# A change to a kernel

A Trainium2 kernel in raw Bass. Each change is traced through the code before it is run; then its result is given, and at the end why.

## The inputs

From the reference program:

~~~python
D_MODEL = 1024
BATCH = 1
SEQ = 512
DEPTH = 2
HEAD_DIM = 64
A_Q_HEADS = 8
A_KV_HEADS = 2
WINDOW = 128
ROPE_DIM = HEAD_DIM // 4
ROPE_THETA = 500000.0
B_HEADS = 4
B_DK = 64
B_DV = 64
C_HEADS = 4
C_DK = 64
C_DV = 64
CONV_WIDTH = 4
CHUNK = 64
D_FF = -(-8 * D_MODEL // (3 * 256)) * 256
D_MIX = A_Q_HEADS * HEAD_DIM + B_HEADS * B_DV + C_HEADS * C_DV
C_CONV_CH = C_HEADS * (2 * C_DK + C_DV)
IN_SIZES = (A_Q_HEADS * HEAD_DIM, A_KV_HEADS * HEAD_DIM, A_KV_HEADS * HEAD_DIM,
            B_HEADS * B_DK, B_HEADS * B_DK, B_HEADS * B_DV, B_HEADS * B_DV,
            C_CONV_CH, C_HEADS * C_DV, C_HEADS, C_HEADS)
D_IN = sum(IN_SIZES)
NORM_EPS = 1e-6
GRID_W = 64
CTX_LEN = 256
A_HEADS = 8
A_HEAD_DIM = 64
ROPE_THETA_2 = 10000.0
Q_BLOCK = 128
B_HEAD_DIM = 128
B_CHUNK = 128
B_CONV = 3
POOL_WINDOWS = (2, 4, 8, 16)
POOL_GROUP = D_MODEL // 4
N_EXPERTS = 16
EC_FACTOR = 2
D_EXPERT = 1024
A_Q = A_HEADS * A_HEAD_DIM
A_KV = A_KV_HEADS * A_HEAD_DIM
def setup_inputs(seed=0):
    out = dict(first_inputs(seed))
    for name, value in second_inputs(seed + 1).items():
        if name != "x":
            out[name + "_2"] = value
    return out
def setup_inputs(seed=0):
    import zlib
    import numpy as np
    out = dict(_drawn_inputs(seed))
    spreads = {}
    factors = {'attn_q_norm': 8.0,
     'attn_k_norm': 8.0,
     'attn_sinks': 8.0,
     'hgrn_out_norm': 5.556,
     'gdn_out_norm': 7.043,
     'ctx_2': 3.091,
     'g_norm1_2': 8.0,
     'g_norm2_2': 6.673,
     'g_qnorm_2': 8.0,
     'g_knorm_2': 8.0,
     'g_hnorm_2': 8.0,
     'g_final_2': 2.965}
    for name, (base, spread) in spreads.items():
        noise = np.random.default_rng([zlib.crc32(name.encode()), seed]).standard_normal(out[name].shape)
        drawn = base * np.exp(spread * noise) if base else spread * noise
        out[name] = __import__('jax').numpy.asarray(drawn.astype(out[name].dtype))
    for name, factor in factors.items():
        out[name] = (out[name] * factor).astype(out[name].dtype)
    return out
~~~

## The kernel

This version passes the check below. Parts that the changes do not touch are left out, as marked.

~~~python
from contextlib import ExitStack
import numpy as np
import concourse.bass as bass
from concourse import mybir
ALU = mybir.AluOpType
ACT = mybir.ActivationFunctionType
F32 = mybir.dt.float32
I32 = mybir.dt.int32
F32R = mybir.dt.float32r
AX = mybir.AxisListType
P = 128
D = 1024
KB = D // P
T = 512
NT = T // P
TC = 256
# ... lines 17 to 19 left out
E = 16
# ... lines 21 to 26 left out
NEG = -1e30
POOLS = (2, 4, 8, 16)
CTX_BLOCKS = (4, 5, 10, 11, 12, 13, 14, 15, 16, 17, 22)
M_BACK = (1, 0, 5, 4, 3, 2)
# ... lines 31 to 43 left out
def constants():
    i = np.arange(P)
    row, col = i[:, None], i[None, :]
# ... lines 47 to 57 left out
    for m in range(P):
        base, d = m // 64 * 64, m % 64
# ... lines 60 to 76 left out
    first = {}
# ... lines 78 to 95 left out
        lo, hi = w // 2, w - 1 - w // 2
# ... lines 97 to 99 left out
def packed(tables):
    at, n = {}, 0
    for name, a in tables.items():
        at[name] = (n, n + a.shape[1])
# ... lines 104 to 109 left out
def rows(v):
# ... lines 111 to 143 left out
        self.weights, self.layer, self.v, self.cond, self.to = weights, layer, v, cond, to
        self.bias = f"ada_b{layer}" if weights == "ada_w" else f"b_mod{layer}"
PLANS = {
# ... lines 147 to 161 left out
SIGNALS = {
# ... lines 163 to 210 left out
    "gu": "TensorE: a block of gate, then of up", "ff_exp": "ScalarE: silu(gate)", "ff": "VectorE: silu(gate) up",
    "down": "TensorE: a block of the output", "down_x": "VectorE: added to x",
    "ctx_in": "DMA: the context and the layer's tables", "pool_in": "DMA: the pooling tables",
    "lin_c": "TensorE: a block of the context's projection", "proj_c": "ScalarE: in SBUF",
# ... lines 215 to 225 stand in the diff
    "r_sub": "VectorE: less their maxima", "r_exp": "ScalarE: exponentials",
    "r_tok": "TensorE: h by tokens, half a tile", "r_tok_sb": "ScalarE: in SBUF", "r_aff": "VectorE: affinities",
    "r_affT": "TensorE: turned", "r_affT_sb": "ScalarE: in SBUF", "r_thr": "VectorE: each expert's 64th largest",
    "r_thr_rows": "TensorE: on all partitions", "r_thr_sb": "ScalarE: in SBUF", "r_marks": "VectorE: marks to be counted",
    "r_count": "TensorE: their running counts", "r_pg": "VectorE: a tile's gates by slot", "r_pgT": "TensorE: turned",
    "r_pgT_sb": "ScalarE: in SBUF", "x_sel": "TensorE: a pair's tokens", "x_sel_sb": "ScalarE: in SBUF",
    "e_gate": "TensorE: a pair's gates", "e_up": "TensorE: its ups", "e_exp": "ScalarE: silu(gate)",
    "e_act": "VectorE: silu(gate) up", "aT": "TensorE: turned", "aT_sb": "ScalarE: in SBUF",
    "e_down": "TensorE: a pair's output", "y_sb": "ScalarE: in SBUF", "pooled": "VectorE: a pooled group",
}
# ... lines 236 to 248 stand in the diff
    general, first_t, even_t, pool_t = (packed(t)[1] for t in constants())
    with ExitStack() as ctx:
        sizes = {"ring": RING * PANEL, "consts": general["freq"][1], "stage_tables": pool_t["count16"][1],
                 "params": par["final"][1], "x": KB * T, "h": KB * T, "mix": KB * T, "proj": 23 * T, "work": 15 * T,
# ... lines 253 to 260 left out
        proj_all, work, small = (plain[n] for n in ("proj", "work", "small"))
        proj = proj_all[:, :].rearrange("p (k t) -> p k t", k=23)
        ps = ctx.enter_context(nc.psum_tensor("ps", [P, 8, 512], F32))
        sem = {name: ctx.enter_context(nc.semaphore(name)) for name in SIGNALS if name not in TAKES}
        sem |= {name: sem[other] for name, other in TAKES.items()}
# ... lines 266 to 268 left out
        def table(where, name):
            return stage_tables[:, where[name][0]:where[name][1]]
# ... lines 271 to 273 left out
        def cut(buffer, start, size, **shape):
            v = buffer[:, start:start + size]
            if not shape:
                return v
            names_ = " ".join(shape)
            return v.rearrange(f"p ({names_}) -> p {names_}", **shape)
# ... lines 280 to 282 left out
        stats = small[:, 192:640]
        mixflat = mix.rearrange("p k t -> p (k t)")
        creps = [cut(mixflat, at, KB * 32, k=KB, r=32) for at in (3072, 3328)]
        mod_rows = cut(mixflat, 3584, 512, b=2, n=256)
        creps_late, mod_rows_late = cut(proj_all, 10240, KB * 32, k=KB, r=32), cut(proj_all, 10496, 512, b=2, n=256)
        hflat = h.rearrange("p k t -> p (k t)")
# ... lines 289 to 294 stand in the diff
        sq, rstd = two(work, 1024), two(work, 2048)
        sq_mix, sq_proj, sq_work = (cut(v, at, KB * T, k=KB, t=T) for v, at in ((proj_all, 4096), (proj_all, 0), (work, 0)))
        cos_t, sin_t = work[:, 0:T], work[:, T:2 * T]
# ... lines 298 to 321 left out
        g_al = (cut(proj_all, 3072, 1024, g=16, t=64), cut(hbuf, 2048, 1024, g=16, t=64))
        g_eg = two(proj_all, 1024)
        g_s = cut(work, 7168, 256, b=2, e=P)
        g_rhs, g_vnew, g_stmp = work[:, 7424:7680], work[:, 6144:6400], cut(work, 6400, 256, b=2, e=P)
# ... lines 326 to 334 left out
        def ctx_proj(i):
            if 2 <= i < 8:
                return work[:, 6144 + (i - 2) * TC:6144 + (i - 1) * TC]
            if i in (1, 10):
                return {1: proj_all[:, 22 * T:22 * T + TC], 10: proj_all[:, 5 * T:5 * T + TC]}[i]
            at = even_t["mask_b"][1] + {0: 0, 8: 1, 9: 2}[i] * TC
            return stage_tables[:, at:at + TC]
# ... lines 342 to 355 stand in the diff
        h_tok, sel = cut(mixflat, 0, 4096, n=4, f=D), cut(work, 0, 4096, n=4, c=D)
        r_pg, x_sel, e_act = work[:, 6144:7168], cut(work, 4096, 1024, k=KB, c=P), work[:, 5120:6144]
        r_pgT, y_store = cut(hbuf, 0, 4096, i=8, t=T), cut(proj_all, 0, 8192, i=8, d=D)
# ... lines 359 to 451 left out
        def ff_high(k):
            if 4 <= k < 20:
                return (mix if k < 12 else h)[:, (k - 4) % 8, :]
            at = {0: 4096, 1: 4608, 2: 0, 3: 512, 20: 3072, 21: 3584}[k]
            return work[:, at:at + T]
        def even_block(s):
            n, at, width = even_blocks[s]
# ... lines 459 to 466 left out
        def make_link(eng, name):
            count = [0]
            def link(ins):
                count[0] += 1
                ins.then_inc(sem[name], 1)
                eng.wait_ge(sem[name], count[0])
# ... lines 473 to 475 left out
        def _(sp):
            for n, (src, k, width) in enumerate(panels):
# ... lines 478 to 485 left out
                sp.dma_start(slot(n), src).then_inc(slot_in[seat[n]], 16)
# ... lines 487 to 489 left out
        def _(pe):
            due = Due(sem)
            at, free, splits = [0], [0], [0]
            def mm(o, lhsT, rhs, start, stop, signal=None, **kw):
                i = pe.matmul(o, lhsT, rhs, start=start, stop=stop, **kw)
                if signal:
                    i.then_inc(sem[signal], 1)
                elif free[0]:
                    i.then_inc(sem["panel_used"], free[0])
                    free[0] = 0
# ... lines 500 to 503 left out
            def turn(o, i, signal=None, n=P):
                t = pe.transpose(o, i, ident[0:n, 0:n])
                if signal:
                    t.then_inc(sem[signal], 1)
# ... lines 508 to 517 left out
            def modulation(name):
                plan = PLANS[name]
# ... lines 520 to 535 left out
            def mod_columns(i):
                pe.wait_ge(*due("mod_sb"))
                if i >= 2:
                    pe.wait_ge(*due("mod_ready"))
# ... lines 540 to 546 left out
            def late_vector(plan, i):
                if i >= 2:
                    pe.wait_ge(*due("mod_ready"))
# ... lines 550 to 582 left out
            def project_in():
                def sums(n):
# ... lines 585 to 651 left out
            def mod_panels(plan, i, first, bank, reread=()):
                vec = plan[i]
                if first == 0 and i in reread:
                    pe.wait_ge(*due("mod_ready"))
                for j in (first, first + 1):
                    w = panel()
                    for k in (2 * j, 2 * j + 1):
                        for g in range(4):
                            mm(ps[32 * g:32 * g + 32, bank, 0:256], creps[vec.cond][:, k, :],
                               w[:, k % 2, g * 256:g * 256 + 256],
                               k == 0, k == KB - 1, "mod_row" if k == KB - 1 and g == 3 else None)
                    free[0] += 1
            def mod_turn(i, bank):
                pe.wait_ge(*due("mod_sb"))
                for j in range(2):
                    turn(ps[:, bank, 256 + j * P:384 + j * P], mod_rows[:, i % 2, j * P:j * P + P], "mod_tr" if j else None)
# ... lines 668 to 724 left out
            def hgrn(l):
                chunk_turns(proj[:, 10:12, :], 2, 4, "b_v")
                for n in range(len(LEVELS) + 1):
# ... lines 728 to 735 left out
                    for pair in range(2):
                        for c in range(NT):
                            for j in range(1 if n == 1 else 2):
                                lo = c * P + 64 * j
                                at = lo + 64 if n == 1 else lo
# ... lines 741 to 771 left out
            def delta(l):
# ... lines 773 to 819 left out
                for g in range(16):
                    for r in (lower, upper):
                        t = pe.matmul(at_block(r, 0, g), g_Yc[r, g, :], ident[r, r], start=True, stop=True)
                        if g % 8 == 7 and r is upper:
                            t.then_inc(sem["g_t"], 1)
                mod_turn(4, 4)
                pe.wait_ge(*due("g_t_sb", 2))
                for n in range(len(LEVELS) - 2):
                    for half in range(2):
                        pe.wait_ge(*due("g_al"))
# ... lines 830 to 832 left out
                    if n == 0:
                        pe.wait_ge(*due("gn"))
                        pe.wait_ge(*due("mod_ready"))
# ... lines 836 to 853 left out
                for c in range(NT):
# ... lines 855 to 858 left out
                    pe.wait_ge(*due("g_rhs"))
# ... lines 860 to 911 left out
            def project_even():
                plan = PLANS["even"]
                n_c, w, held = 0, None, False
                def sums(n):
# ... lines 916 to 923 left out
                for i, b in enumerate(EVEN_ORDER):
# ... lines 925 to 953 left out
                    if i == 13:
                        pe.wait_ge(*due("mod_ready", 2))
# ... lines 956 to 959 left out
                        for j in range(6):
                            src = ctx_proj(10)[0:16, j * P:j * P + P] if j < 2 else proj[0:16, 4, (j - 2) * P:(j - 1) * P]
# ... lines 962 to 964 left out
                    if i == EVEN_HEADS + 2:
                        pe.wait_ge(*due("m_raw"))
# ... lines 967 to 973 left out
            def attention():
# ... lines 975 to 977 left out
                for j in range(6):
                    src = ctx_proj(1)[:, j * P:j * P + P] if j < 2 else proj[:, 5, (j - 2) * P:(j - 1) * P]
                    turn(ps[:, 4 + j // 4, j % 4 * P:j % 4 * P + P], src, "vt" if j == 5 else None)
                pe.wait_ge(*due("krep_sb", 4))
                pe.wait_ge(*due("vt_sb"))
                def unit(i):
                    return i // 8 * 2 + i % 2, i % 8 // 2
                def scores(i):
# ... lines 986 to 990 left out
                def turns(i):
                    bank = 4 + i % 2 * 2
# ... lines 993 to 1009 left out
                tiles = 8 * NT
                scores(0)
                scores(1)
                for i in range(tiles):
# ... lines 1014 to 1018 left out
                    if i > 2 and i % 2:
                        pe.wait_ge(*due("e_out", 2 if i == 27 else 1))
# ... lines 1021 to 1023 left out
                output(tiles // 2 - 1)
                pe.wait_ge(*due("e_recip"))
                recip_rows((2, 3))
                due("e_out")
# ... lines 1028 to 1034 stand in the diff
                            pe.wait_ge(*due("m_tok_sb"))
                        for b in range(4):
                            blk = (6 if what == 0 else 2) + b
                            full = (14 if what == 0 else 10) + b
                            src = ctx_proj(blk)[:, j * P:j * P + P] if j < 2 else proj[:, full, (j - 2) * P:(j - 1) * P]
                            turn(ps[:, j % 4 if what == 0 else (j + 2) % 4, b * P:b * P + P], src, "m_tok" if b == 3 else None)
                due("m_tok_sb", 4)
                pe.wait_ge(*due("cond"))
                vector(0, 4)
                pe.wait_ge(*due("m_lf"))
# ... lines 1045 to 1103 stand in the diff
            def experts(l):
                router = par[f"router{l}"][0]
                for k in range(KB):
                    pe.wait_ge(*due("h"))
# ... lines 1108 to 1110 left out
                pe.wait_ge(*due("r_raw_sb"))
# ... lines 1112 to 1260 left out
        def _(act):
# ... lines 1262 to 1267 left out
            def to(signal, ins):
                ins.then_inc(sem[signal], 1)
# ... lines 1270 to 1311 left out
            def split_block(s):
                src, hi = even_block(s)
# ... lines 1314 to 1418 left out
            def row_out(i, bank):
                act.wait_ge(*due("mod_row"))
                to("mod_sb", f(mod_rows[:, i % 2, :], ps[:, bank, 0:256], ACT.Copy))
# ... lines 1422 to 1425 left out
            def hgrn():
                act.wait_ge(*due("b_v"))
                to("b_v_sb", f(b_vt, ps[:, 4:6, :].rearrange("p b (c f) -> p (b c) f", c=2), ACT.Copy))
                for n in range(len(LEVELS)):
                    act.wait_ge(*due("b_diff"))
# ... lines 1431 to 1436 left out
                act.wait_ge(*due("b_qd"))
# ... lines 1438 to 1445 left out
                act.wait_ge(*due("b_kdT"))
# ... lines 1447 to 1449 left out
            def delta(l):
                act.wait_ge(*due("g_gates"))
# ... lines 1452 to 1461 left out
                act.wait_ge(*due("g_v"))
# ... lines 1463 to 1478 left out
                act.wait_ge(*due("g_diff"))
# ... lines 1480 to 1571 left out
            def project_even():
# ... lines 1573 to 1579 left out
                for i, b in enumerate(EVEN_ORDER):
# ... lines 1581 to 1605 left out
                    if i == 14:
                        act.wait_ge(*due("m_gates"))
# ... lines 1608 to 1631 left out
            def attention():
                for i in range(4):
                    act.wait_ge(*due("krep"))
                    g, c = i // 2, i % 2
                    dst = e_krep[:, g, 0:TC] if c else e_krep[:, g, TC:TC + T]
# ... lines 1637 to 1646 left out
                for i in range(8 * NT):
# ... lines 1648 to 1650 left out
                    bank = 4 + i % 2 * 2
                    f(e_probT[:, i % 2, 0:4, :], ps[:, bank, :].rearrange("p (j q) -> p j q", j=4), ACT.Copy)
                    to("probT_sb", f(e_probT[:, i % 2, 4:6, :], ps[:, bank + 1, 0:256].rearrange("p (j q) -> p j q", j=2),
                                     ACT.Copy))
            def mlstm():
                conditions("moe")
# ... lines 1657 to 1663 stand in the diff
                to("m_ln", f(m_b, m_b, ACT.Ln, bias=1.0))
                act.wait_ge(*due("m_b"))
# ... lines 1666 to 1686 stand in the diff
                split_panel()
                split_mix(0, 4)
            def experts(l):
                act.wait_ge(*due("r_logits"))
                to("r_raw_sb", f(r_raw, ps[:, 0, 0:P], ACT.Copy))
                act.wait_ge(*due("r_sub"))
# ... lines 1693 to 1696 left out
                for i in range(8):
                    n, half = i // 2, i % 2
                    act.wait_ge(*due("r_tok"))
# ... lines 1700 to 1745 left out
            act.dma_start(stage_tables[:, 0:first_t["band0"][1]], a["first"]).then_inc(sem["const_in"], 16)
# ... lines 1747 to 1767 left out
            act.dma_start(stage_tables[:, 0:even_t["mask_b"][1]], a["even"]).then_inc(sem["ctx_in"], 16)
# ... lines 1769 to 1796 left out
        def _(dve):
            due = Due(sem)
            link = make_link(dve, "dve_step")
            tt, ts, stt = dve.tensor_tensor, dve.tensor_scalar, dve.scalar_tensor_tensor
            def to(signal, ins):
                ins.then_inc(sem[signal], 1)
# ... lines 1803 to 1808 left out
            def conditions(name):
# ... lines 1810 to 1813 left out
                at = 0
# ... lines 1815 to 1821 left out
            def mod_column(plan, n, late=False):
                vec = plan[n]
                dve.wait_ge(*due("mod_tr"))
                at = (6 + n % 2, 256) if late else (2 + n % 2, 0)
                turned = ps[:, at[0], at[1]:at[1] + 256].rearrange("p (j r) -> p j r", j=2)
# ... lines 1827 to 1831 left out
                if n == len(plan) - 1:
                    dve.wait_ge(*due("mod_ready", len(plan)))
# ... lines 1834 to 1872 left out
            def windows(l):
                to("krep_pad", dve.memset(krep[:, :, 0:P], 0.0))
                def maxima(hd):
# ... lines 1876 to 1883 left out
                def normalise(hd):
                    o = 24 * (hd % 2)
                    dve.wait_ge(*due("w_att"))
# ... lines 1887 to 1911 left out
            def columns_out(plan, i, bank):
                vec = plan[i]
                dve.wait_ge(*due("mod_tr"))
                turned = ps[:, bank, 256:512].rearrange("p (j g r) -> p g j r", j=2, g=4)
                for w, dst in enumerate(vec.to):
                    ins = tt(mod[:, dst, vec.v, :].rearrange("p (g j) -> p g j", j=2), turned[:, :, :, 16 * w],
                             param(vec.bias)[:, vec.v * KB:vec.v * KB + KB].rearrange("p (g j) -> p g j", j=2), ALU.add)
                to("mod_ready", ins)
            def coefficients(l):
                dve.wait_ge(*due("mod_ready", 6))
# ... lines 1922 to 2054 left out
            def delta(l):
# ... lines 2056 to 2090 left out
                dve.wait_ge(*due("g_decay"))
# ... lines 2092 to 2095 left out
                for half in range(2):
                    dve.wait_ge(*due("g_score", 2))
# ... lines 2098 to 2100 left out
                for hd in range(H1):
                    dve.wait_ge(*due("g_score"))
# ... lines 2103 to 2145 left out
                for c in range(NT):
                    dve.wait_ge(*due("g_r"))
# ... lines 2148 to 2215 left out
            def attention():
                def maxima(i):
# ... lines 2218 to 2222 left out
                def outputs(pair):
                    b, n = pair // NT, pair % NT
                    dve.wait_ge(*due("e_att"))
                    to("e_out", dve.tensor_copy(mix[:, b, n * P:n * P + P], ps[:, 7, 256:384]))
                def reciprocals(lo, hi):
                    to("e_recip", dve.reciprocal(e_den[:, lo:hi], e_den[:, lo:hi]))
                tiles = 8 * NT
# ... lines 2230 to 2242 left out
                for b in range(4):
                    if b == 0:
                        dve.wait_ge(*due("e_out", tiles // 2 + 1))
                    if b == 2:
                        outputs(tiles // 2 - 1)
                        dve.wait_ge(*due("e_out"))
                    dve.wait_ge(*due("e_rows"))
                    link(tt(mix[:, b, :], mix[:, b, :], ps[:, b, :], ALU.mult))
                due("probT", 2)
            def lower_block(s):
                src, hi = even_block(s)
# ... lines 2254 to 2272 left out
            def project_even():
                plan = PLANS["even"]
                scale = float(np.float32(P ** -0.5))
# ... lines 2276 to 2321 left out
            def mlstm():
                plan = PLANS["moe"]
                conditions("moe")
                dve.wait_ge(*due("m_raw"))
                raw = m_raw.rearrange("p (j d g h) -> p j d g h", j=6, d=2, g=2)
                bias = param("b_gate").rearrange("p (d g h) -> p d g h", d=2, g=2)
                for d in range(2):
                    for g, dst in ((0, m_ig), (1, m_lf)):
                        i = tt(dst[:, d, :].rearrange("p (j h) -> p j h", j=6), raw[:, :, d, g, :],
                               bias[:, d:d + 1, g, :].to_broadcast([P, 6, 4]), ALU.add)
# ... lines 2332 to 2421 stand in the diff
                for hd in range(4):
                    dve.wait_ge(*due("m_hT"))
                    i = stt(out=mix[:, 4 + hd, :], in0=ps[:, 2 + hd, :], scalar=param("hnorm", hd), in1=g[:, hd, :],
                            op0=ALU.mult, op1=ALU.mult)
                link(i)
            def experts(gate, l):
# ... lines 2428 to 2430 left out
                dve.wait_ge(*due("r_turned"))
# ... lines 2432 to 2439 left out
                for i in range(CAP // 8):
                    src, dst = r_affT[0:E, i % 2, :], r_affT[0:E, (i + 1) % 2, :]
# ... lines 2442 to 2446 left out
                def each(v):
# ... lines 2448 to 2593 left out
~~~

## The check

Each version is built for the chip and then run in the instruction-level simulator with its race detector on. The run must end, and the outputs must be finite and agree with the reference within bounds. A version can fail by a data race, a semaphore race, a deadlock, NaN or inf, wrong values, a read of memory that it has not written, or a refusal by the build. The simulator fills memory that was never written with NaN and refuses most reads of bytes that still belong to an earlier tile.

## Change 1, to the kernel above

~~~diff
--- before.py
+++ after.py
@@ -215,11 +215,13 @@
     "m_gates": "TensorE: gates by tokens", "m_raw": "ScalarE: in SBUF", "m_tok": "TensorE: a tile of v or k by tokens",
     "m_tok_sb": "ScalarE: in SBUF", "m_sp": "VectorE: gates with bias", "m_ln": "ScalarE: log(1 + exp(-|f|))",
     "m_lf": "VectorE: log forget gates", "m_b": "TensorE: their sums", "m_b_sb": "ScalarE: in SBUF",
-    "m_a": "VectorE: input gates less the sums", "m_rows": "TensorE: a step's row of them, on all partitions",
+    "m_a": "VectorE: input gates less the sums", "m_turned": "TensorE: log weights by rows, or back",
+    "m_cm": "VectorE: running maxima over a tile", "m_prevs": "VectorE: the maximum before each tile", "m_M": "VectorE: a token's maximum, negated",
+    "m_rows": "TensorE: a step's masked maxima, on all partitions",
     "m_cols": "VectorE: a step's exponents", "m_ws": "ScalarE: weights of keys and of the state",
-    "m_log": "VectorE: log weights", "m_exp": "ScalarE: weights", "m_qk": "TensorE: q k", "m_w": "VectorE: weighted scores",
-    "m_wT": "TensorE: turned", "m_wT_sb": "ScalarE: in SBUF", "m_inter": "TensorE: q against the state",
-    "m_num": "TensorE: scores against v", "m_kw": "VectorE: weighted keys", "m_ds": "TensorE: what a step adds",
+    "m_exp": "ScalarE: weights", "m_qk": "TensorE: q k", "m_w": "VectorE: weighted scores",
+    "m_wi": "ScalarE: it, weighted", "m_inter": "TensorE: q against the state",
+    "m_num": "TensorE: scores against v", "m_kw": "ScalarE: weighted keys", "m_ds": "TensorE: what a step adds",
     "m_state": "VectorE: the state after a step", "m_ss": "VectorE: sums of squares", "m_rs": "ScalarE: reciprocal roots",
     "m_h": "VectorE: normalised output", "m_hT": "TensorE: a head of it by features",
     "r_logits": "TensorE: router logits by experts", "r_raw_sb": "ScalarE: in SBUF", "r_turned": "TensorE: logits by tokens",
@@ -236,13 +238,13 @@
 TAKES = {
     "b_far": "b_v", "b_far_sb": "b_v_sb", "b_spread": "b_v_sb",
     "gated": "b_z",
-    "e_recip": "e_out", "e_att": "g_r", "e_rows": "g_r", "m_sp": "b_z", "m_cols": "b_f", "m_log": "b_diff", "m_ss": "b_qd", "r_sub": "g_diff",
+    "e_recip": "e_out", "e_att": "g_r", "e_rows": "g_r", "m_sp": "b_z", "m_cols": "b_f", "m_ss": "b_qd", "r_sub": "g_diff",
     "m_raw": "b_ez", "m_ln": "b_lf", "m_b_sb": "g_gates_sb", "m_ws": "b_decay", "m_exp": "g_decay", "hi": "g_decay",
     "m_rs": "g_kdf", "r_exp": "g_ln", "r_affT_sb": "g_cols", "r_thr_sb": "g_k_sb", "e_exp": "ff_exp",
-    "m_gates": "g_gates", "m_tok": "b_v", "m_b": "b_kdT", "m_wT": "g_t", "r_tok": "g_v",
+    "m_gates": "g_gates", "m_tok": "b_v", "m_b": "b_kdT", "m_rows": "g_t", "m_inter": "g_t", "m_cm": "m_a", "m_prevs": "m_a", "m_M": "m_a", "m_wi": "m_kw", "r_tok": "g_v",
     "r_affT": "g_cum", "r_thr_rows": "g_k", "half_used": "g_k", "x_sel": "g_vn",
-    "r_raw_sb": "vt_sb", "r_turned": "b_score", "m_rows": "b_score", "m_ds": "b_ds", "m_qk": "g_r", "w_att": "g_r", "m_inter": "g_brows", "m_num": "g_score",
-    "m_w": "g_rhs", "m_kw": "g_al",
+    "r_raw_sb": "vt_sb", "r_turned": "b_score", "m_turned": "b_score", "m_ds": "b_ds", "m_qk": "g_r", "w_att": "g_r", "m_num": "g_score",
+    "m_w": "g_rhs",
 }
 def build(nc, args, out, par):
     a = args
@@ -289,6 +291,13 @@
         ones, ident, halves = const("ones"), const("ident"), const("halves")
         def two(buffer, at):
             return cut(buffer, at, 2 * T, b=2, t=T)
+        def m_cell(base, i):
+            return ps[:, base + i // 3, i % 3 * (P + 1):(i % 3 + 1) * (P + 1)]
+        def m_parts(base, v):
+            whole = v.rearrange("p i e -> p (i e)")
+            six, two_ = 6 * (P + 1), 8 * (P + 1)
+            return ((ps[:, base:base + 2, 0:six // 2], whole[:, 0:six].rearrange("p (b f) -> p b f", b=2)),
+                    (ps[:, base + 2, 0:two_ - six], whole[:, six:two_]))
         def four(buffer, at):
             return cut(buffer, at, 4 * T, h=4, t=T)
         hbuf = h.rearrange("p k t -> p (k t)")
@@ -342,14 +351,17 @@
         e_krep, e_vtok = cut(hbuf, 0, 1536, g=2, t=768), cut(hbuf, 1536, 768, j=6, f=P)
         e_prob, e_probT = cut(work, 0, 1536, i=2, k=768), cut(work, 1536, 1536, i=2, j=6, q=P)
         e_den = stats[:, 64:96]
-        m_kt, m_vt = cut(hbuf, 0, 3072, j=6, f=T), cut(work, 0, 3072, j=6, f=T)
-        m_wT, m_z = cut(hbuf, 3072, 1024, i=8, t=P), cut(work, 3072, 1024, i=8, e=P)
-        m_h = cut(work, 4096, 2048, j=4, f=T)
-        m_wt_raw, m_kw, m_tmp = (cut(proj_all, 1024 * i, 1024, i=8, t=P) for i in range(3))
+        m_kt, m_vt = cut(hbuf, 0, 3072, j=6, f=T), cut(work, 0, 6 * 516, j=6, h=4, e=P + 1)
+        m_z, m_h = cut(work, 3096, 8 * (P + 1), i=8, e=P + 1), cut(work, 4128, 2048, j=4, f=T)
+        m_wT = [cut(proj_all, at, 1024, i=8, t=P) for at in (0, 2048)]
+        m_tmp = [cut(buffer, at, 8 * (P + 1), i=8, e=P + 1) for buffer, at in ((proj_all, 7168), (work, 6176))]
+        m_kw = [cut(proj_all, at, 1024, i=8, t=P) for at in (1024, 7168)]
+        m_max, m_negM = [hbuf[0:64, at:at + 256] for at in (3072, 3328)], hbuf[0:64, 3584:3712]
         m_raw = stats[:, 336:432]
-        m_ig, m_lf, m_b, m_a, m_tot = (cut(stats, 96 + 48 * i, 48, d=2, n=24) for i in range(5))
-        (m_n, m_prev, m_M, m_end, m_neg, m_wi, m_floor, m_ws, m_dec, m_rs, m_rm, m_am, m_u, m_v) = (
-            stats[:, 336 + 8 * i:344 + 8 * i] for i in range(14))
+        m_a, m_prev = (cut(stats, at, 64, d=2, n=32) for at in (0, 336))
+        m_ig, m_lf, m_b, m_ws, m_tot = (cut(stats, 96 + 48 * i, 48, d=2, n=24) for i in range(5))
+        m_end, m_dec, m_floor, m_wi = m_ig, m_lf, m_b, cut(stats, 400, 48, d=2, n=24)
+        m_u, m_prev_rows, m_max_rows = stats[:, 64:72], stats[0:64, 88:89], stats[0:64, 89:90]
         r_aff, r_gt, r_eq, r_sel, r_slot, r_tmp = (cut(stats, 64 * i, 64, n=4, e=E) for i in range(6))
         r_top, r_need, r_max, r_thr = stats[:, 384:392], stats[:, 392:408], stats[:, 408:412], stats[:, 412:428]
         r_affT, r_thr_rows, r_raw = two(work, 6144), work[:, 7168:7296], work[:, 7296:7424]
@@ -1028,7 +1040,21 @@
             def mlstm():
                 def vector(i, bank):
                     for first in (0, 2):
-                        mod_panels(PLANS["moe"], i, first, bank, (3, 4))
+                        mod_panels(PLANS["moe"], i, first, bank, (2, 3))
+                def adds(step):
+                    tiles = (step, M_BACK[step])
+                    for i in range(8):
+                        mm(m_cell(2, i), m_kw[step == 1][:, i, :], m_vt[:, tiles[i // 4], i % 4, :], True, True,
+                           "m_ds" if i == 7 else None)
+                def log_rows(step):
+                    tiles = (step, M_BACK[step])
+                    for d, mask in enumerate(("mask_b", "mask_f")):
+                        mm(ps[:, d, :].rearrange("p (h t) -> p h t", h=4), ident,
+                           table(even_t, mask).unsqueeze(1).to_broadcast([P, 4, P]), True, False)
+                        for hd in range(4):
+                            row = 32 * d + 4 * tiles[d] + hd
+                            mm(ps[:, d, hd * P:hd * P + P], ident[0:64, row:row + 1].to_broadcast([64, P]), m_negM,
+                               False, hd == 3, "m_rows" if d and hd == 3 else None)
                 for what in range(2):
                     for j in range(6):
                         if what or j >= 4:
@@ -1045,59 +1071,54 @@
                 for d, which in enumerate(("upto", "from")):
                     mm(ps[:, 6, d * 32:d * 32 + 24], const(which), m_lf[:, d, :], True, True)
                     mm(ps[:, 6, 64 + d * 32:64 + d * 32 + 24], ones, m_lf[:, d, :], True, True, "m_b" if d else None)
+                vector(1, 5)
                 pe.wait_ge(*due("m_a"))
-                for step in range(6):
+                turn(ps[0:64, 7, 0:P], m_a.rearrange("p d n -> p (d n)"), "m_turned")
+                mod_turn(0, 4)
+                mod_turn(1, 5)
+                pe.wait_ge(*due("m_cm"))
+                mm(ps[:, 7, P:P + 64], m_max_rows.to_broadcast([64, P]), ident[0:64, 0:64], True, True, "m_turned")
+                vector(2, 0)
+                pe.wait_ge(*due("m_prevs"))
+                turn(ps[0:64, 6, 192:192 + P], m_prev.rearrange("p d n -> p (d n)"), "m_turned")
+                pe.wait_ge(*due("m_M"))
+                turn(ps[:, 7, 320:384], m_negM, "m_turned", 64)
+                pe.wait_ge(*due("m_kw"))
+                adds(0)
+                mod_turn(2, 0)
+                vector(3, 1)
+                pe.wait_ge(*due("m_kw"))
+                pe.wait_ge(*due("m_state"))
+                adds(1)
+                mod_turn(3, 1)
+                pe.wait_ge(*due("mod_ready", 2))
+                log_rows(2)
+                for step in range(2, 6):
                     tiles = (step, M_BACK[step])
-                    if step:
-                        pe.wait_ge(*due("m_state"))
+                    pe.wait_ge(*due("m_state"))
                     for i in range(8):
-                        col = m_a[:, i // 4, tiles[i // 4] * 4 + i % 4:tiles[i // 4] * 4 + i % 4 + 1]
-                        mm(ps[:, i // 4, i % 4 * P:i % 4 * P + P], col.to_broadcast([P, P]), ident, True, True,
-                           "m_rows" if i == 7 else None)
-                    if step < 2:
-                        vector(1 + 2 * step, 5 - step)
-                        mod_turn(2 * step, 4 + 2 * step)
-                    if step == 2:
-                        pe.wait_ge(*due("mod_ready"))
-                    if step >= 2:
-                        for i in range(8):
-                            t0 = (tiles[i // 4] - 2) * P
-                            mm(ps[:, 2 + i // 4, i % 4 * P:i % 4 * P + P], proj[:, 6 + i % 4, t0:t0 + P],
-                               proj[:, 10 + i % 4, t0:t0 + P], True, True, "m_qk" if i == 7 else None)
-                        for i in range(8):
-                            t0 = (tiles[i // 4] - 2) * P
-                            mm(ps[:, 6 + i // 4, i % 4 * P:i % 4 * P + P], proj[:, 6 + i % 4, t0:t0 + P], m_z[:, i, :],
-                               True, True)
-                        if step == 2:
-                            mod_turn(4, 5)
-                            pe.wait_ge(*due("mod_ready"))
-                        pe.wait_ge(*due("m_w"))
-                        for i in range(8):
-                            turn(ps[:, i // 4, i % 4 * P:i % 4 * P + P], m_wt_raw[:, i, :], "m_wT" if i == 7 else None)
-                        for i in range(8):
-                            t0 = (tiles[i // 4] - 2) * P
-                            mm(ps[:, 2, i:i + 1], proj[:, 6 + i % 4, t0:t0 + P], m_n[:, i:i + 1], True, True,
-                               "m_inter" if i == 7 else None)
-                        pe.wait_ge(*due("m_wT_sb"))
-                        if step == 2:
-                            pe.wait_ge(*due("mod_ready"))
-                        for i in range(8):
-                            mm(ps[:, 4 + i // 4, i % 4 * P:i % 4 * P + P], m_wT[:, i, :],
-                               m_vt[:, tiles[i // 4], i % 4 * P:i % 4 * P + P], True, True, "m_num" if i == 7 else None)
+                        t0 = (tiles[i // 4] - 2) * P
+                        mm(m_cell(2, i), proj[:, 6 + i % 4, t0:t0 + P], m_z[:, i, :], True, True, "m_inter" if i == 7 else None)
+                    pe.wait_ge(*due("m_exp"))
+                    for i in range(8):
+                        t0 = (tiles[i // 4] - 2) * P
+                        mm(ps[:, i // 4, i % 4 * P:i % 4 * P + P], proj[:, 10 + i % 4, t0:t0 + P],
+                           proj[:, 6 + i % 4, t0:t0 + P], True, True, "m_qk" if i == 7 else None)
                     if step < 5:
-                        pe.wait_ge(*due("m_kw"))
-                        for i in range(8):
-                            mm(ps[:, i // 4, i % 4 * P:i % 4 * P + P], m_kw[:, i, :],
-                               m_vt[:, tiles[i // 4], i % 4 * P:i % 4 * P + P], True, True)
-                        for i in range(8):
-                            mm(ps[:, 3, i:i + 1], m_kw[:, i, :], ones[:, 0:1], True, True, "m_ds" if i == 7 else None)
-                        if step < 2:
-                            vector(2 + 2 * step, 6 - step)
-                            mod_turn(1 + 2 * step, 5 - step)
-                vector(5, 0)
-                mod_turn(5, 0)
+                        pe.wait_ge(*due("m_wi", 2))
+                        adds(step)
+                    pe.wait_ge(*due("m_w"))
+                    if step < 5:
+                        log_rows(step + 1)
+                    for i in range(8):
+                        mm(m_cell(5, i), m_wT[step % 2][:, i, :], m_vt[:, tiles[i // 4], i % 4, :], True, True,
+                           "m_num" if i == 7 else None)
+                due("m_wi")
+                for i in (4, 5):
+                    vector(i, i - 4)
+                    mod_turn(i, i - 4)
                 pe.wait_ge(*due("m_h"))
-                due("mod_ready")
+                due("mod_ready", 2)
                 for hd in range(4):
                     for j in range(4):
                         turn(ps[:, 2 + hd, j * P:j * P + P], m_h[:, j, hd * P:hd * P + P], "m_hT" if j == 3 else None)
@@ -1657,7 +1678,9 @@
                 for what in range(2):
                     for j in range(6):
                         act.wait_ge(*due("m_tok"))
-                        to("m_tok_sb", f((m_kt if what else m_vt)[:, j, :], ps[:, j % 4 if what == 0 else (j + 2) % 4, :], ACT.Copy))
+                        src = ps[:, j % 4 if what == 0 else (j + 2) % 4, :]
+                        to("m_tok_sb", f(m_kt[:, j, :], src, ACT.Copy) if what else
+                           f(m_vt[:, j, :, 0:P], src.rearrange("p (h e) -> p h e", h=4), ACT.Copy))
                 act.wait_ge(*due("m_sp"))
                 link(f(m_b, m_lf, ACT.Abs))
                 link(f(m_b, m_b, ACT.Exp, scale=-1.0))
@@ -1666,21 +1689,38 @@
                 link(f(m_b, ps[:, 6, 0:64].rearrange("p (d n) -> p d n", d=2)[:, :, 0:24], ACT.Copy))
                 to("m_b_sb", f(m_tot, ps[:, 6, 64:128].rearrange("p (d n) -> p d n", d=2)[:, :, 0:24], ACT.Copy))
                 row_out(0, 4)
-                for step in range(6):
-                    act.wait_ge(*due("m_cols"))
-                    link(f(m_ws, m_ws, ACT.Exp))
-                    to("m_ws", f(m_dec, m_dec, ACT.Exp))
-                    if step < 2:
-                        row_out(1 + 2 * step, 5 - step)
-                        row_out(2 + 2 * step, 6 - step)
-                    if step >= 2:
-                        link(f(m_wi, m_wi, ACT.Exp))
-                        link(f(m_floor, m_floor, ACT.Exp, scale=-1.0))
-                        act.wait_ge(*due("m_log"))
-                        to("m_exp", f(m_wt_raw, m_wt_raw, ACT.Exp))
-                        act.wait_ge(*due("m_wT"))
-                        to("m_wT_sb", f(m_wT, ps[:, 0:2, :].rearrange("p b (i t) -> p (b i) t", i=4), ACT.Copy))
-                row_out(5, 0)
+                row_out(1, 5)
+                def columns_of(step):
+                    return [(i, i // 4, 4 * (step, M_BACK[step])[i // 4] + i % 4) for i in range(8)]
+                def weighted_keys(step):
+                    tiles = (step, M_BACK[step])
+                    for i, d, n in columns_of(step):
+                        ins = f(m_kw[step == 1][:, i, :], m_kt[:, tiles[d], i % 4 * P:i % 4 * P + P], ACT.Copy,
+                                scale=m_ws[:, d, n:n + 1])
+                    to("m_kw", ins)
+                act.wait_ge(*due("m_cols"))
+                link(f(m_ws, m_ws, ACT.Exp))
+                to("m_ws", f(m_dec, m_dec, ACT.Exp))
+                weighted_keys(0)
+                row_out(2, 0)
+                weighted_keys(1)
+                act.wait_ge(*due("m_cols"))
+                link(f(m_floor, m_floor, ACT.Exp))
+                link(f(m_wi, m_wi, ACT.Exp))
+                row_out(3, 1)
+                for step in range(2, 6):
+                    act.wait_ge(*due("m_rows"))
+                    for i, d, n in columns_of(step):
+                        ins = f(m_wT[step % 2][:, i, :], ps[:, d, i % 4 * P:i % 4 * P + P], ACT.Exp, bias=m_a[:, d, n:n + 1])
+                    to("m_exp", ins)
+                    if step < 5:
+                        weighted_keys(step)
+                    act.wait_ge(*due("m_inter"))
+                    for i, d, n in columns_of(step):
+                        ins = f(m_tmp[step % 2][:, i, :], m_cell(2, i), ACT.Copy, scale=m_wi[:, d, n:n + 1])
+                    to("m_wi", ins)
+                row_out(4, 0)
+                row_out(5, 1)
                 act.wait_ge(*due("m_ss"))
                 link(f(stats[:, 16:32], stats[:, 0:16], ACT.Ln, scale=1.0 / P, bias=EPS))
                 to("m_rs", f(stats[:, 16:32], stats[:, 16:32], ACT.Exp, scale=-0.5))
@@ -2332,90 +2372,115 @@
                 to("m_sp", i)
                 dve.wait_ge(*due("m_ln"))
                 to("m_lf", stt(out=m_lf, in0=m_lf, scalar=0.0, in1=m_b, op0=ALU.min, op1=ALU.subtract))
+                dve.memset(stats[:, 0:64], 0.0)
+                dve.memset(m_prev, NEG)
+                for v in m_max:
+                    dve.memset(v, NEG)
+                link(dve.memset(m_vt[:, :, :, P:P + 1], 1.0))
                 dve.wait_ge(*due("m_b_sb"))
-                to("m_a", tt(m_a, m_ig, m_b, ALU.subtract))
-                link(dve.memset(m_z, 0.0))
-                link(dve.memset(m_n, 0.0))
-                link(dve.memset(m_prev, NEG))
-                link(dve.memset(m_h, 0.0))
-                dve.wait_ge(*due("m_tok_sb", 12))
-                dve.wait_ge(*due("m_a"))
-                def both(v, tiles):
-                    return [v[:, d, 4 * tiles[d]:4 * tiles[d] + 4] for d in range(2)]
-                def eight(v):
-                    return v.unsqueeze(2).to_broadcast([P, 8, P])
+                to("m_a", tt(m_a[:, :, 0:24], m_ig, m_b, ALU.subtract))
+                due("m_tok_sb", 12)
+                due("m_a")
+                def in_step(v, step):
+                    one, other = v[:, 0, 4 * step:4 * step + 4], v[:, 1, 4 * M_BACK[step]:4 * M_BACK[step] + 4]
+                    return bass.AP(tensor=one.tensor, offset=one.offset,
+                                   ap=[one.ap[0], [other.offset - one.offset, 2], [1, 4]])
+                def by_d(v):
+                    return v.rearrange("p (d h) e -> p d h e", d=2)
+                dve.wait_ge(*due("m_turned"))
+                src, dst = m_max
+                link(dve.tensor_copy(src[:, 64:192], ps[0:64, 7, 0:P]))
+                for k in (1, 2, 4, 8, 16, 32, 64):
+                    tt(dst[0:32, 64:192], src[0:32, 64:192], src[0:32, 64 - k:192 - k], ALU.max)
+                    link(tt(dst[32:64, 64:192], src[32:64, 64:192], src[32:64, 64 + k:192 + k], ALU.max))
+                    src, dst = dst, src
+                dve.tensor_copy(m_max_rows[0:32, :], src[0:32, 191:192])
+                to("m_cm", dve.tensor_copy(m_max_rows[32:64, :], src[32:64, 64:65]))
+                due("m_cm")
+                columns_out(plan, 0, 4)
+                columns_out(plan, 1, 5)
+                dve.wait_ge(*due("m_turned"))
                 for step in range(6):
+                    tiles = [(i, M_BACK[i]) for i in range(step, min(step + 2, 6))]
+                    for d in range(2):
+                        n = 4 * tiles[0][d]
+                        i = tt(m_end[:, d, n:n + 4], ps[:, 7, P + 32 * d + n:P + 32 * d + n + 4], m_prev[:, d, n:n + 4], ALU.max)
+                    link(i)
+                    if step < 5:
+                        for d in range(2):
+                            n, m = 4 * tiles[0][d], 4 * tiles[1][d]
+                            i = tt(m_prev[:, d, m:m + 4], m_tot[:, d, n:n + 4], m_end[:, d, n:n + 4], ALU.add)
+                        if step < 4:
+                            link(i)
+                        else:
+                            to("m_prevs", i)
+                            dve.wait_ge(*due("m_prevs"))
+                tt(m_dec, m_prev[:, :, 0:24], m_end, ALU.subtract)
+                to("m_cols", tt(m_ws, m_a[:, :, 0:24], m_end, ALU.subtract))
+                dve.wait_ge(*due("m_turned"))
+                link(dve.tensor_copy(m_prev_rows, ps[0:64, 6, 192:193]))
+                to("m_M", ts(m_negM, src[:, 64:192], m_prev_rows, -1.0, ALU.max, ALU.mult))
+                due("m_M")
+                dve.wait_ge(*due("m_turned"))
+                negM = ps[:, 7, 320:384].rearrange("p (d n) -> p d n", d=2)[:, :, 0:24]
+                tt(m_wi, m_prev[:, :, 0:24], negM, ALU.add)
+                to("m_cols", tt(m_floor, negM, m_b, ALU.subtract))
+                def decay(step):
+                    link(tt(by_d(m_z), by_d(m_z), in_step(m_dec, step).unsqueeze(3).to_broadcast([P, 2, 4, P + 1]), ALU.mult))
+                def gain():
+                    dve.wait_ge(*due("m_ds"))
+                    for added, z in m_parts(2, m_z):
+                        i = tt(z, z, added, ALU.add)
+                    to("m_state", i)
+                    dve.wait_ge(*due("m_state"))
+                dve.wait_ge(*due("m_ds"))
+                for added, z in m_parts(2, m_z):
+                    i = dve.tensor_copy(z, added)
+                to("m_state", i)
+                dve.wait_ge(*due("m_state"))
+                columns_out(plan, 2, 0)
+                dve.wait_ge(*due("m_ws"))
+                decay(1)
+                gain()
+                columns_out(plan, 3, 1)
+                due("m_kw", 2)
+                for step in range(2, 6):
                     tiles = (step, M_BACK[step])
-                    dve.wait_ge(*due("m_rows"))
-                    rows_ = ps[:, 0:2, :].rearrange("p b (i s) -> p (b i) s", i=4)
-                    link(dve.tensor_reduce(m_am, rows_, AX.X, ALU.max))
-                    if step >= 2:
-                        for d, name in enumerate(("mask_f", "mask_b")):
-                            i = tt(m_wt_raw[:, 4 * d:4 * d + 4, :], rows_[:, 4 * d:4 * d + 4, :],
-                                   table(even_t, name).unsqueeze(1).to_broadcast([P, 4, P]), ALU.add)
-                        link(i)
-                        link(dve.tensor_reduce(m_rm, m_wt_raw, AX.X, ALU.max))
-                        link(tt(m_M, m_rm, m_prev, ALU.max))
-                        link(tt(m_wi, m_prev, m_M, ALU.subtract))
-                        for d in range(2):
-                            i = tt(m_floor[:, 4 * d:4 * d + 4], both(m_b, tiles)[d], m_M[:, 4 * d:4 * d + 4], ALU.add)
-                        link(i)
-                    link(tt(m_end, m_am, m_prev, ALU.max))
-                    link(tt(m_dec, m_prev, m_end, ALU.subtract))
+                    wT, tmp = m_wT[step % 2], m_tmp[step % 2]
+                    dve.wait_ge(*due("m_exp"))
+                    dve.wait_ge(*due("m_qk"))
+                    to("m_w", tt(wT, wT, ps[:, 0:2, :].rearrange("p b (i t) -> p (b i) t", i=4), ALU.mult))
+                    if step < 5:
+                        decay(step)
+                        gain()
+                    dve.wait_ge(*due("m_wi", 2 if step < 5 else 1))
+                    dve.wait_ge(*due("m_num"))
+                    for num, v in m_parts(5, tmp):
+                        i = tt(v, v, num, ALU.add)
+                    link(i)
+                    n = tmp[:, :, P:P + 1].rearrange("p i e -> p (i e)")
+                    link(stt(out=m_u, in0=n, scalar=-1.0, in1=n, op0=ALU.mult, op1=ALU.max))
+                    u = m_u.rearrange("p (d h) -> p d h", d=2)
+                    link(tt(u, u, in_step(m_floor, step), ALU.max))
+                    link(dve.reciprocal(m_u, m_u))
+                    if step >= 4:
+                        link(tt(tmp[:, :, 0:P], tmp[:, :, 0:P], m_u.unsqueeze(2).to_broadcast([P, 8, P]), ALU.mult))
                     for d in range(2):
-                        s = slice(4 * d, 4 * d + 4)
-                        tt(m_ws[:, s], both(m_a, tiles)[d], m_end[:, s], ALU.subtract)
-                        i = tt(m_prev[:, s], both(m_tot, tiles)[d], m_end[:, s], ALU.add)
-                    to("m_cols", i)
-                    if step >= 2:
-                        to("m_log", tt(m_wt_raw, m_wt_raw, eight(m_M), ALU.subtract))
-                        if step == 2:
-                            columns_out(plan, 3, 4)
-                        dve.wait_ge(*due("m_exp"))
-                        dve.wait_ge(*due("m_qk"))
-                        link(tt(m_wt_raw, m_wt_raw, ps[:, 2:4, :].rearrange("p b (i s) -> p (b i) s", i=4), ALU.mult))
-                        to("m_w", dve.tensor_reduce(m_rs, m_wt_raw, AX.X, ALU.add))
-                    if step < 5:
-                        dve.wait_ge(*due("m_ws"))
-                        for d in range(2):
-                            s = slice(4 * d, 4 * d + 4)
-                            i = tt(m_kw[:, s, :], m_kt[:, tiles[d], :].rearrange("p (h f) -> p h f", h=4),
-                                   m_ws[:, s].unsqueeze(2).to_broadcast([P, 4, P]), ALU.mult)
-                        to("m_kw", i)
-                    else:
-                        due("m_ws")
-                    for i, bank in {0: ((0, 4),), 1: ((1, 5), (2, 6)), 2: ((4, 5),)}.get(step, ()):
-                        columns_out(plan, i, bank)
-                    if step >= 2:
-                        dve.wait_ge(*due("m_inter"))
-                        link(tt(m_z, m_z, eight(m_dec), ALU.mult))
-                        link(tt(m_tmp, ps[:, 6:8, :].rearrange("p b (i s) -> p (b i) s", i=4), eight(m_wi), ALU.mult))
-                        link(tt(m_u, ps[:, 2, 0:8], m_wi, ALU.mult))
-                        link(tt(m_u, m_u, m_rs, ALU.add))
-                        link(stt(out=m_v, in0=m_u, scalar=-1.0, in1=m_u, op0=ALU.mult, op1=ALU.max))
-                        link(tt(m_v, m_v, m_floor, ALU.max))
-                        link(dve.reciprocal(m_v, m_v))
-                        dve.wait_ge(*due("m_num"))
-                        link(tt(m_tmp, m_tmp, ps[:, 4:6, :].rearrange("p b (i s) -> p (b i) s", i=4), ALU.add))
-                    else:
-                        link(tt(m_z, m_z, eight(m_dec), ALU.mult))
-                    if step < 5:
-                        link(tt(m_n, m_n, m_dec, ALU.mult))
-                        dve.wait_ge(*due("m_ds"))
-                        link(tt(m_z, m_z, ps[:, 0:2, :].rearrange("p b (i s) -> p (b i) s", i=4), ALU.add))
-                        to("m_state", tt(m_n, m_n, ps[:, 3, 0:8], ALU.add))
-                    if step >= 2:
-                        link(tt(m_tmp, m_tmp, eight(m_v), ALU.mult))
-                        for d in range(2):
-                            o = m_h[:, tiles[d] - 2, :].rearrange("p (h e) -> p h e", h=4)
-                            link(tt(o, o, m_tmp[:, 4 * d:4 * d + 4, :], ALU.add))
+                        o = m_h[:, tiles[d] - 2, :].rearrange("p (h e) -> p h e", h=4)
+                        part = tmp[:, 4 * d:4 * d + 4, 0:P]
+                        if step >= 4:
+                            i = tt(o, o, part, ALU.add)
+                        else:
+                            i = tt(o, part, m_u[:, 4 * d:4 * d + 4].unsqueeze(2).to_broadcast([P, 4, P]), ALU.mult)
+                    link(i)
+                for i in (4, 5):
+                    columns_out(plan, i, i - 4)
                 sqr = cut(proj_all, 0, 2048, j=4, f=T)
                 link(tt(sqr, m_h, m_h, ALU.mult))
                 to("m_ss", dve.tensor_reduce(stats[:, 0:16], sqr.rearrange("p j (h e) -> p (j h) e", h=4), AX.X, ALU.add))
                 dve.wait_ge(*due("m_rs"))
                 hs = m_h.rearrange("p j (h e) -> p (j h) e", h=4)
                 to("m_h", tt(hs, hs, stats[:, 16:32].unsqueeze(2).to_broadcast([P, 16, P]), ALU.mult))
-                columns_out(plan, 5, 0)
                 dve.wait_ge(*due("mod_ready", 6))
                 lower_panels()
                 g = proj[:, 18:22, :]
~~~

### Trace

1. Hunks in order.
- SIGNALS/TAKES: `m_log`, `m_wT` and `m_wT_sb` go; `m_turned` takes `b_score`; `m_rows` and `m_inter` take `g_t`; `m_cm`, `m_prevs`, `m_M` take `m_a`; `m_wi` takes `m_kw`, which now has its own semaphore.
- Helpers: `m_cell` (129-column cells, three to a bank) and `m_parts`.
- Buffers: `m_vt` gains a ones column; `m_z`, `m_h`, `m_tmp`, `m_kw`, `m_wT` and the stats slices move; `m_max` and `m_negM` are new.
- TensorE: vectors reordered, `adds` (banks 2-4), `log_rows` (banks 0-1), numerators (banks 5-7).
- ScalarE: weighted keys, biased Exp, scaled copies.
- VectorE: scan, recurrence of maxima, state, outputs.

2. Sizes. `m_vt` is 6·516 = 3096 at work 0; `m_z` is 3096..4128; `m_h` 4128..6176; `m_tmp[1]` 6176..7208, inside 7680. In `proj_all`, `m_wT` is 0..1024 and 2048..3072, `m_kw` is 1024..2048 and 7168..8192, `m_tmp[0]` is 7168..8200. Blocks 6-9 (q) and 10-13 (k) are 3072..7168, and the gate blocks begin at 18·512 = 9216. Of the v blocks 14-17, only 14, 15 and the first 8 columns of 16 are overwritten, after their turns were read through `m_tok`. Stats: `m_a` 0..64, `m_tot` to 336, `m_prev` 336..400, `m_wi` 400..448, exactly the end of the slice. `m_prev` covers `m_raw`, but its memset follows the `m_raw` reads on VectorE and the `m_ln` wait.

3. Does `m_kw` count consistently? ScalarE raises it for keys 0 and 1 (1, 2), then keys and `m_wi` in steps 2, 3, 4 (4, 6, 8), then `m_wi` in step 5 (9). TensorE waits 1, 2, 4, 6, 8 and consumes 9. VectorE consumes `due("m_kw", 2)`, then 4, 6, 8, 9. The counts agree. `m_a` has four raises; TensorE waits four times, and VectorE consumes four. `m_turned` has four raises and four VectorE waits. `g_t` alternates rows and inter for steps 2 to 5; ScalarE waits in that order.

4. Can the vectors deadlock? TensorE runs vector 0, then `m_b`, vector 1, the first turn, `mod_turn(0, 4)` and `mod_turn(1, 5)`; ScalarE supplies `row_out(0, 4)` and `row_out(1, 5)` unconditionally after `m_b_sb`. Vector 2 needs one `mod_ready`, given by `columns_out(plan, 0, 4)`, which needs only the turn already issued. Vector 3 needs the second. ScalarE's second `m_cols` depends on `m_M` and its turn, both before `adds(0)`. VectorE's `columns_out(plan, 2, 0)` needs `mod_turn(2, 0)`, placed after `adds(0)`. `log_rows(2)` waits for two more. The last two are consumed after the loop: six in all. No cycle appears. `mod_rows[:, i % 2]` is reused only after TensorE has waited for the earlier column.

5. Scan. Both `m_max` buffers are NEG outside 64..192; shift 64 reads 0..128 for one half and 128..256 for the other, in bounds. Each `tt` stays in one quadrant, and `link` follows the second. The first copy fills 64:192. `src[0:32, 191]` and `src[32:64, 64]` are the full maxima. Padding rows come from `dve.memset(stats[:, 0:64], 0.0)`, so they are finite.

6. Recurrence. Step 0 has tiles (0, 1), step 1 (1, 0), step 2 (2, 5), step 5 (5, 2); each tile of each direction gets `m_end` once, and `m_prev` of the next is written from `m_tot`. `m_end` overwrites `m_ig` after `m_a` was read, shown by the `m_turned` wait. First-tile `m_prev` is NEG, whose exponentials are 0. `m_floor` is exp(-M-b), bounded by exp(-ig) because M is at least `ig - b`.

7. `in_step` uses a second stride of `24 + 4*(M_BACK[step]-step)` for 24-wide tables: 20, 36, 28, 20, 12 for steps 1 to 5, all positive and inside the row. `decay` has three free dims per operand, which agrees with the three 3-D patterns the Trainium skill gives for a two-tensor VectorE instruction.

8. State and PSUM. Inter(2) reads `m_z` after `m_state` 2; `decay(2)` runs after `m_qk`, issued after inter, and matmuls complete in program order. `adds(2)` enters banks 2-4 after both ScalarE signals, so the inter cells were read. Inter(3) waits for `m_state` 3, after `gain` read them. Numerators in banks 5-7 for step 3 follow `m_w` of step 3, behind VectorE's linked read of step 2. Each cell is a complete group, so clearing bits of the bank loses nothing. In `log_rows` the mask matmul alone starts the bank and the four row matmuls add on disjoint columns, which suits the bit rules of the Trainium skill.

9. Buffers by parity. `m_tmp[0]` is rewritten at step 4 after inter(4), which waits for `m_state` 4, raised in step 3 after VectorE finished step 2. `m_kw[0]` at step 3 is rewritten after `m_rows` 3, issued behind `adds(2)`. `m_h` tiles 0, 3, 1, 2 are assigned in steps 2-3 and added to in steps 4-5, so the removed zeroing is not needed.

10. Which waits are on a new engine? TensorE's `pe.wait_ge(*due("m_exp"))` is: the old printed code waits for `m_exp` on VectorE only. It shares `g_decay` with earlier signals. Four raises meet four TensorE waits here, but the starting count on TensorE depends on `Due` and on earlier consumption in omitted lines. If TensorE's count began behind, q k would overwrite banks 0-1 under ScalarE's Exp. The printed lines do not settle this; it is the main exposure.

11. The orientation: `log_rows` puts keys on partitions, the row of negated maxima on the free axis, and the transposed mask; `m_a` is the per-key bias. The q k operands are swapped to match, and `m_wT` serves directly as lhsT.

12. Weighing: counts, banks and lifetimes close on the printed lines. The riskiest new access is q k into banks 0-1 beneath Exp, closed by `pe.wait_ge(*due("m_exp"))` provided its base is right. A pass is forecast, with a data race there as the chief alternative.

Verdict before the run: it passes the check (chance of passing: 57 in 100).

### Result

The version failed with a data race.

~~~text
PsumBankConflict: PSUM bank conflict (core 0): Activation READ(ps) and the earlier PE WRITE(ps) both use PSUM bank 0, partitions 0-31, and nothing orders them: the earlier instruction is PE instruction #9292 and engine Activation is only synchronized with PE instructions through #9283.
Prior Instruction I-11565 :  PE Matmult wait:S[g_decay]>=1 out=[dt.float32@ps_set:[[4096, 128], [1, 128]]] in=[dt.float32@proj_set+3072:[[11776, 128], [1, 128]], dt.float32@proj_set+5120:[[11776, 128], [1, 128]]] start_tensor_calc=True stop_tensor_calc=True tile_size=(128, 128) tile_position=(0, 0) 
Current Instruction I-17353 : ACT Activation wait:S[g_t]>=5 out=[dt.float32@proj_set:[[11776, 128], [1, 128]]] in=[dt.float32@ps_set:[[4096, 128], [1, 128]], dt.float32@small_set+200:[[640, 128], [1, 1]], 1, 0] func=ActivationFunctionType.Exp 
~~~

## Trying a fix

Step 10 found this. PE #9292 is the first q k matmul of step 2, issued after `m_rows` (#9283) and eight inter matmuls. Its wait asks for `g_decay` >= 1, long met, so ScalarE's Exp of bank 0, at `g_t` >= 5, is not awaited. TensorE needs a count it already keeps: `m_kw`, raised after the Exps.

~~~diff
--- before.py
+++ after.py
@@ -1100,5 +1100,5 @@
                         t0 = (tiles[i // 4] - 2) * P
                         mm(m_cell(2, i), proj[:, 6 + i % 4, t0:t0 + P], m_z[:, i, :], True, True, "m_inter" if i == 7 else None)
-                    pe.wait_ge(*due("m_exp"))
+                    pe.wait_ge(*due("m_kw" if step < 5 else "m_wi"))
                     for i in range(8):
                         t0 = (tiles[i // 4] - 2) * P
@@ -1106,5 +1106,5 @@
                            proj[:, 6 + i % 4, t0:t0 + P], True, True, "m_qk" if i == 7 else None)
                     if step < 5:
-                        pe.wait_ge(*due("m_wi", 2))
+                        pe.wait_ge(*due("m_wi"))
                         adds(step)
                     pe.wait_ge(*due("m_w"))
@@ -1114,5 +1114,4 @@
                         mm(m_cell(5, i), m_wT[step % 2][:, i, :], m_vt[:, tiles[i // 4], i % 4, :], True, True,
                            "m_num" if i == 7 else None)
-                due("m_wi")
                 for i in (4, 5):
                     vector(i, i - 4)
~~~

In steps 2 to 4 the weighted keys' raise follows all eight Exps on ScalarE; in step 5 `m_wi` does, after inter matmuls already issued, so no cycle forms. TensorE's counts become 1, 2, then 3/4, 5/6, 7/8 and 9, equal to the nine raises. No semaphore is added, and VectorE keeps its `m_exp` waits. The remaining risk is a hidden fault in steps 2 to 5, which the failed run had not reached. Chance of passing: 77 in 100.

The patched version passed the check.

The failed run had in fact reached step 2: its message stops at that step's first Exp, whose bias `small_set+200` is column 8 of `m_a`. The pass bears out the cause and the new counts on `m_kw`. The patch cures the race but adds more order than needed: in steps 2 to 4 q k also waits for the weighted keys, and in step 5 for the scaled copies, so the chance to overlap them is given up. The hunks were tested only together, and the patched version was not run on a chip.

## Why change 1 failed

A wait for at least a count does not order the waiter behind the intended raise if raises made before that one already meet it; this follows from how semaphores count, and `TAKES` lets `m_exp` share `g_decay`. The raise that met `g_decay` >= 1 stands in lines left out. Before the change q k went to banks 2-3 and the Exp under `m_exp` worked in SBUF; in steps 2 to 5 TensorE rewrote banks 0-1 only after `m_w`, behind VectorE's own wait for `m_exp`. A chip could be harmed too: by the Trainium skill's PSUM page, hardware neither arbitrates nor stalls but raises an error.

The trace in hindsight. Step 10 named the exposure and its consequence rightly, but left the base open, and step 12 forecast a pass. Its "Four raises meet four TensorE waits here" counts only raises inside `mlstm`; a wait whose count starts behind is satisfied by earlier raises of the shared semaphore. Step 12 is therefore false where it says that the counts close on the printed lines.

Printed lines pointed the other way. The removed TensorE loop never consumed its four `m_exp` raises, so nothing printed shows that engine keeping pace with `g_decay`. Skipped raises are accounted for in lines such as `due("m_tok_sb", 4)`, `due("m_wi")` and `due("m_kw", 2)`. No such catch-up precedes the new wait, while `due = Due(sem)` stands separately in TensorE's and VectorE's code and `dve.wait_ge(*due("g_decay"))` points to earlier raises.

Step 3 has the same gap for two semaphores: it counted `g_t` and `m_turned` from local raises without their bases. The pass of the patched version reports no fault from either. Its `m_a` count needed no such check, since `m_a` has its own semaphore and the names that take it are raised in `mlstm`.

To carry over. When an engine newly waits on a signal that shares a semaphore, check that the count it asks for takes in every earlier raise under every name that shares it; matching raises and waits inside the changed routine does not show that.
